# A change to a kernel

A Trainium2 kernel in raw Bass. Each change is traced through the code before it is run; then its result is given, and at the end why.

## The inputs

From the reference program:

~~~python
D_MODEL = 1024
BATCH = 1
SEQ = 1024
DEPTH = 2
DEC_BATCH = 8
DEC_SEQ = 8
PAST_LEN = 8192
PAGE_SIZE = 128
GLA_HEADS = 4
GLA_DK = 32
GLA_DV = 64
GLA_WIDTH = GLA_HEADS * GLA_DV
GLA_LOWRANK = 16
GLA_GATE_TAU = 16.0
GLA_CHUNK = 32
LRU_WIDTH = 256
LRU_BLOCKS = 4
LRU_BLOCK_W = LRU_WIDTH // LRU_BLOCKS
CONV_WIDTH = 4
LRU_C = 8.0
MLA_HEADS = 8
MLA_NOPE = 64
MLA_ROPE = 32
MLA_V = 64
MLA_WIDTH = MLA_HEADS * MLA_V
MLA_Q_LORA = 256
MLA_KV_LORA = 128
ROPE_THETA = 10000.0
ATTN_Q_BLOCK = 128
MIX_WIDTH = GLA_WIDTH + LRU_WIDTH + MLA_WIDTH
D_FF = -(-8 * D_MODEL // (3 * 256)) * 256
DEEPNORM_ALPHA = (2.0 * DEPTH) ** 0.25
DEEPNORM_BETA = (8.0 * DEPTH) ** -0.25
IN_SIZES = (GLA_HEADS * GLA_DK, GLA_HEADS * GLA_DK, GLA_WIDTH, GLA_WIDTH, GLA_LOWRANK,
            LRU_WIDTH, LRU_WIDTH, MLA_Q_LORA, MLA_KV_LORA, MLA_ROPE)
IN_COLS = sum(IN_SIZES)
kernel_name = 'hybrid_gla_rglru_mla_deepnorm_adaln_step'
~~~

The reference program's inputs, by name, type and shape:

~~~text
x_prompt: float32 [1, 1024, 1024]
x_sample: float32 [8, 8, 1024]
c_prompt: float32 [1, 1024]
c_sample: float32 [8, 1024]
state_gla: float32 [2, 8, 4, 32, 64]
state_lru: float32 [2, 8, 256]
state_conv: float32 [2, 8, 3, 256]
cache_ckv: float32 [2, 640, 128, 128]
cache_krope: float32 [2, 640, 128, 32]
page_table: int32 [8, 64]
ln_in_g: float32 [1024]
ln_in_b: float32 [1024]
w_ada: float32 [2, 1024, 6144]
b_ada: float32 [2, 6144]
w_in: float32 [2, 1024, 1712]
gla_w_gate: float32 [2, 16, 128]
gla_b_gate: float32 [2, 128]
gla_norm_g: float32 [2, 64]
lru_conv_w: float32 [2, 4, 256]
lru_conv_b: float32 [2, 256]
lru_w_a: float32 [2, 4, 64, 64]
lru_b_a: float32 [2, 256]
lru_w_x: float32 [2, 4, 64, 64]
lru_b_x: float32 [2, 256]
lru_lambda: float32 [2, 256]
mla_q_norm_g: float32 [2, 256]
mla_w_uq: float32 [2, 256, 8, 96]
mla_kv_norm_g: float32 [2, 128]
mla_w_uk: float32 [2, 128, 8, 64]
mla_w_uv: float32 [2, 128, 8, 64]
w_out: float32 [2, 1024, 1024]
ln1_g: float32 [2, 1024]
ln1_b: float32 [2, 1024]
ffn_w_gu: float32 [2, 1024, 5632]
ffn_w_down: float32 [2, 2816, 1024]
ln2_g: float32 [2, 1024]
ln2_b: float32 [2, 1024]
~~~

## The kernel

This version passes the check below. Parts that the changes do not touch are left out, as marked.

~~~python
from contextlib import ExitStack
import numpy as np
import concourse.bass as bass
from concourse import mybir
F32 = mybir.dt.float32
BF16 = mybir.dt.bfloat16
F32R = mybir.dt.float32r
I32 = mybir.dt.int32
ALU = mybir.AluOpType
ACT = mybir.ActivationFunctionType
AX = mybir.AxisListType
P = 128
# ... lines 13 to 19 left out
T = TP + TS
NBLK = 9
# ... lines 22 to 24 left out
H_GLA, DK, DV = 4, 32, 64
# ... lines 26 to 49 left out
C_CM, C_ONE, C_SM, C_RT, C_RC, C_CS, C_RM, C_SEL, C_II, C_N = 1164, 1292, 1420, 1932, 2220, 3308, 3820, 3828, 3837, 3901
def up(n):
    return -(-n // 32) * 32
def rows(blk):
    return P if blk < SMP else TS
def constants(n_phys):
# ... lines 56 to 60 left out
        same = t[:, None] // ch == t[None, :] // ch
# ... lines 62 to 68 left out
    for h in range(H_GLA):
        c[DK * h:DK * h + DK, C_BD + DV * h:C_BD + DV * h + DV] = 1.0
# ... lines 71 to 92 left out
def build(nc, a, out, n_phys):
    ctx = ExitStack()
    with ctx:
        base0 = -(-nc.sbuf_base // 64) * 64
        def at(name, off, shape, dt=F32):
            return nc.alloc_sbuf_tensor_at(name, shape, dt, offset=base0 + off)[:]
# ... lines 99 to 101 left out
        CST = at("consts", o_c, [P, C_N])
# ... lines 103 to 123 left out
        GQT = at("gqT", o, [P, T]); o += up(T * 4)
# ... lines 125 to 136 left out
        PSUM = ctx.enter_context(nc.psum_tensor("psum", [P, 8, 512], F32))
        def bank(i, n=1):
            return PSUM[:, i:i + n, :].rearrange("p b x -> p (b x)")
        ident = CST[:, C_ID:C_ID + P]
        ones = CST[:, C_ONE:C_ONE + P]
# ... lines 142 to 171 left out
        def bc(ap, n):
            return ap.unsqueeze(len(ap.shape)).to_broadcast(list(ap.shape) + [n])
# ... lines 174 to 222 left out
        def group_norm(name, zr, g_col, b_col, sh, sc, added, rows_at, back_psum):
# ... lines 224 to 245 left out
            def back(pe, g, c):
# ... lines 247 to 254 left out
                for blk in blks[g]:
                    r, t1 = rows(order[blk]), order[blk] * P - t0
                    ins = pe.transpose(back_psum(g, c)[:, t1:t1 + r],
                                       zr(blk)[0:r, c // 4, c % 4 * P:c % 4 * P + P], CST[0:r, C_ID:C_ID + r])
# ... lines 259 to 363 left out
        def of(name, at=None):
# ... lines 365 to 387 left out
        def ada_turn(pe, p):
            for m in (2 * p, 2 * p + 1):
                ins = pe.matmul(bank(7)[:, m * 9:m * 9 + 9], AEV[:, (m % 2) * P:(m % 2) * P + P],
                                CST[:, C_SEL:C_SEL + 9], start=True, stop=True)
# ... lines 392 to 431 left out
        def stage_in():
# ... lines 433 to 445 left out
            with nc.Block() as block:
# ... lines 447 to 497 left out
                def read(eng, par, g):
# ... lines 499 to 511 left out
                    else:
                        t0, w = GROUPS[n]
                        wp = min(t0 + w, TP) - t0
                        if i == 0:
                            ins = put(GQT[:, t0:t0 + w], ps[:, 0:w], DK ** -0.5)
# ... lines 517 to 564 left out
                def _(dve):
# ... lines 566 to 569 left out
                    def kr_rope():
                        v = CST[:, C_RT:C_RT + NBLK * 32].rearrange("p (b x) -> p b x", b=NBLK)
# ... lines 572 to 598 left out
                            ins = dve.scalar_tensor_tensor(dq, dq, RQ[:, 0, blk:blk + 1], GQ, ALU.mult, ALU.mult)
                            if blk == NBLK - 1:
                                ins.then_inc(s_mn, 1)
                    lk = chain(dve, "in_dve")
                    for k in range(KD):
                        dve.wait_ge(s_hh, k + 1)
                        dve.tensor_tensor(HIL[:, k].bitcast(F32R), HT[:, k], HIN[:, k], ALU.subtract).then_inc(s_hl, 1)
                        dve.wait_ge(s_bh, k + 1)
                        dve.tensor_tensor(WBL[:, k].bitcast(F32R), WBR[:, k], wbh(k), ALU.subtract).then_inc(s_bl, 1)
                    for k in range(KD):
                        dve.wait_ge(s_ah, k + 1)
                        dve.tensor_tensor(WAL[:, k].bitcast(F32R), WAR[:, k], WAH[:, k], ALU.subtract).then_inc(s_al, 1)
                    for g in range(len(items)):
                        if g == GT0 - 6:
                            split(0)
                        elif g >= GT0 and (g - GT0) % 3 == 0 and (g - GT0) // 3 + 1 < NT:
                            split((g - GT0) // 3 + 1)
                        if g % 2 == 1:
                            read(dve, 1, g)
                            latent_norm(g)
                @block.gpsimd
                def _(pool):
                    pool.memset(TOKB[TS:P, SMP, :], 0.0).then_inc(s_mz, 1)
                    pool.wait_ge(s_mz, 1)
                    pool.wait_ge(s_mm, GT0)
                    pool.memset(LXP[:, :, 0:3], 0.0)
        LR, XC = HT[:, 0:2], HT[:, 2:4]
        LA = at("lru_a", o_lxp, [P, 2, T])
        o = o_small
        WLRU = at("w_lru", o, [P, 2, 2, P]); o += up(4 * P * 4)
        CVS = at("conv_state", o, [P, 2, SB, 3]); o += up(2 * SB * 3 * 4)
        CVO = at("conv_new", o, [P, 2, 9, 3]); o += up(2 * 27 * 4 + 8)
        H0 = at("lru_h0", o, [P, 2, SB]); o += up(2 * SB * 4)
        HN = at("lru_hn", o, [P, 2, 9]); o += up(72 + 24)
        SPL = at("softplus", o, [P, 2, 2]); o += up(32)
        SP8 = at("softplus8", o, [P, 2]); o += up(32)
        assert o <= r1
        o = r2
        GB = at("log_forget", o, [P, NBLK, P]); o += up(NBLK * P * 4)
        o_gx = o
        GX = at("gla_tmp", o, [P, 5, H_GLA * DV]); o += up(5 * 256 * 4)
        GSQ = at("gla_squares", o_lxp, [P, 6, H_GLA * DV])
# ... lines 641 to 647 stand in the diff
        AM = at("gla_attn", o, [P, 2, H_GLA, P]); o += up(4096)
        SR = at("gla_state_ring", o, [P, 12, DV]); o += up(12 * DV * 4)
        SBD = at("gla_state_blocks", o, [P, 8, 256]); o += up(8 * 1024)
        SSC = at("gla_sample_states", o, [P, SB, DV]); o += up(SB * DV * 4)
        GLT = at("glrT", o, [LOWRANK + 1, T])
        WG = at("gla_w_gate", o + up(T * 4), [LOWRANK + 1, P])
        GN = at("gla_norm_g", o_small + 2880, [P, DV])
        assert o_small + 2880 + 256 <= r1
        LI = [at("lru_i_0", o, [P, T]), at("lru_i_1", o_gx, [P, T])]
        LV = [at("lru_inv_0", o, [P, T]), at("lru_inv_1", o_gx, [P, T])]
        Q2M = at("gla_q_by_seq", o, [P, SB, TS]); o += up(SB * TS * 4)
        K2M = at("gla_k_by_seq", o, [TS, SB, P]); o += up(SB * P * 4)
        GS = at("gla_rms", o, [P, NBLK * H_GLA]); o += up(NBLK * 16)
        assert o <= (end - 1024) // 32 * 32, (o, end)
        def stage_gla():
            s_in, s_si, s_out, s_z, s_g1 = sem("gla_in"), sem("gla_states_in"), sem("gla_stored"), sem("gla_zeroed"), sem("glrT_ones")
            s_li, s_st, s_cv = sem("lru_weights_in"), sem("conv_state_placed"), sem("conv_rows_kept")
            s_xc, s_g, s_r, s_sp, s_l, s_la, s_th, s_lv = (sem(x) for x in (
                "xc_ready", "lru_gate_in_psum", "lru_sigmoid_done", "softplus_done", "decay_log", "decay_exp", "lru_tanh",
                "lru_inverse"))
            s_lf, s_lq, s_ix, s_h, s_ge, s_hn, s_mx, s_ln, s_wg = (sem(x) for x in (
                "lru_factor", "lru_root", "lru_ix", "lru_h", "lru_gelu", "lru_last", "lru_mixed", "lru_log", "gate_weighted"))
            s_gt, s_gc, s_gp, s_a, s_ab = (sem(x) for x in (
                "glrT_in_psum", "glrT_copied", "gate_in_psum", "gate_abs_ln", "log_forget_ready"))
            s_cum, s_cl, s_e, s_f, s_at_, s_am, s_o, s_u, s_uh, s_s, s_bd = (sem(x) for x in (
                "cumulated", "clamped", "gla_exp", "gla_factors", "attn_in_psum", "attn_masked",
                "gla_o_in_psum", "update_in_psum", "update_half_in_psum", "states_ready", "state_blocks_ready"))
            s_oc, s_k2, s_n, s_sq, s_sw, s_og, s_t, s_tc, s_td = (sem(x) for x in (
                "gla_o_copied", "sample_factors", "gla_rms_sum", "gla_rms_root", "gate_silu", "gla_gated", "gla_turned",
                "gla_turn_read_act", "gla_turn_read_dve"))
            s_aw = [sem("w_ada_pair_0_in"), sem("w_ada_pair_1_in")]
            s_aa, s_ac, s_at, s_av = sem("ada_rows_in_psum"), sem("ada_rows_kept"), sem("ada_turned"), sem("ada_ready")
            s_az = sem("ada_bank_zero")
            pairs = range(M_G1 // 2 if layer[0] == DEPTH - 1 else 0, ADA_PAIRS)
            HALVES = [(0, 6), (6, NBLK)]
            turns = [(c, b0, b1) for b0, b1 in ((0, 4), (4, 6), (6, NBLK)) for c in range(2)]
            GCHUNKS = [(0, 4), (4, 8), (8, NBLK)]
            def chunks(blk):
                return P // GC if blk < SMP else SB
            def gate_rows(g):
                b0, b1 = GCHUNKS[g]
                return (P, (b1 - b0) * P) if g < 2 else (TS, P)
            with nc.Block() as block:
                @block.sync
                def _(sp):
                    sp.dma_start(CVS, of("conv_state")).then_inc(s_li, 16)
                    sp.dma_start(WG[0:LOWRANK], of("gla_w_gate")).then_inc(s_in, 16)
                    sp.dma_start(WG[LOWRANK:LOWRANK + 1], of("gla_b_gate")).then_inc(s_in, 16)
                    sp.dma_start(WLRU, of("w_lru")).then_inc(s_li, 16)
                    sp.dma_start(H0, of("lru_state")).then_inc(s_li, 16)
                    sp.dma_start(GN, of("gla_norm_g").partition_broadcast(P)).then_inc(s_si, 16)
                    sp.dma_start(SSC, of("gla_state")).then_inc(s_si, 16)
                    ada_load(sp, pairs, s_aw, s_aa)
                    sp.wait_ge(s_cv, 1)
                    sp.dma_start(of("conv_out"), CVO).then_inc(s_out, 16)
                    sp.wait_ge(s_hn, 1)
                    sp.dma_start(of("lru_out"), HN).then_inc(s_out, 16)
                    sp.wait_ge(s_s, SMP)
                    sp.dma_start(of("gla_prompt"), SR[:, 4 * SMP % 12]).then_inc(s_out, 16)
                    sp.wait_ge(s_s, NBLK)
                    sp.dma_start(of("gla_sample"), SSC).then_inc(s_out, 16)
                    sp.wait_ge(s_out, 64)
                @block.gpsimd
                def _(pool):
                    pool.memset(GLT, 1.0).then_inc(s_g1, 1)
                    pool.memset(TOKA[TS:P, SMP, :], 0.0).then_inc(s_z, 1)
                    pool.memset(OG[TS:P, SMP, :], 0.0).then_inc(s_z, 1)
# ... lines 715 to 721 stand in the diff
                    lk(pool.tensor_copy(LXS[:, 0, :, 0:3], CVS[:, 0, :, :]))
                    pool.tensor_copy(LXS[:, 1, :, 0:3], CVS[:, 1, :, :]).then_inc(s_st, 1)
                    for c in range(2):
                        lk(pool.tensor_copy(CVO[:, c, 0, :], LXP[:, c, TP:TP + 3]))
                        ins = pool.tensor_copy(CVO[:, c, 1:9, :], LXS[:, c, :, ST:ST + 3])
                        if c == 0:
                            lk(ins)
                    ins.then_inc(s_cv, 1)
                    for c in range(2):
                        pool.wait_ge(s_r, 6 * (c + 1))
                        pool.tensor_tensor(XC[:, c], LI[c], XC[:, c], ALU.mult).then_inc(s_ix, 1)
                    pool.wait_ge(s_sw, 1)
                    pool.wait_ge(s_si, 32)
                    gate = TOKA[:, :, 256:512].rearrange("p b (h v) -> p b h v", h=H_GLA)
                    for h in range(H_GLA):
                        ins = pool.tensor_tensor(gate[:, :, h, :], gate[:, :, h, :],
                                                 GN.unsqueeze(1).to_broadcast([P, NBLK, DV]), ALU.mult)
                    ins.then_inc(s_wg, 1)
                    for c in range(2):
                        pool.wait_ge(s_ge, c + 1)
                        pool.wait_ge(s_h, c + 1)
                        pool.wait_ge(s_hn, 1)
                        pool.tensor_tensor(XC[:, c], LG[:, c], XC[:, c], ALU.mult).then_inc(s_mx, 1)
                @block.tensor
                def _(pe):
                    for g, (b0, b1) in enumerate(GCHUNKS):
                        for b in range(b0, b1):
                            n = rows(b)
                            ins = pe.transpose(bank(g)[0:LOWRANK, (b - b0) * P:(b - b0) * P + n], TOKB[0:n, b, 0:LOWRANK],
                                               CST[0:n, C_ID:C_ID + n])
                        ins.then_inc(s_gt, 1)
                    pe.wait_ge(s_in, 32)
                    for g, (b0, b1) in enumerate(GCHUNKS):
                        pe.wait_ge(s_gc, g + 1)
                        for b in range(b0, b1):
                            n = rows(b)
                            ins = pe.matmul(bank(3 + g)[0:n, (b - b0) * P:(b - b0) * P + P], GLT[:, b * P:b * P + n], WG,
                                            start=True, stop=True)
                        ins.then_inc(s_gp, 1)
                    def cumulate(blk):
                        n, nch = rows(blk), chunks(blk)
                        cg, cl = (C_GP, C_LP) if blk < SMP else (C_GS, C_LS)
                        if blk:
                            pe.wait_ge(s_f, blk)
                        pe.matmul(bank(0)[:, 0:2 * n + nch], GB[0:n, blk, :], CST[0:n, cg:cg + 2 * n + nch],
                                  start=True, stop=True)
                        pe.matmul(bank(1)[0:n, 0:P], CST[0:n, cl:cl + n], GB[0:n, blk, :], start=True, stop=True)
                        pe.transpose(bank(1)[0:n, P:2 * P], GKT[:, blk * P:blk * P + n], ident).then_inc(s_cum, 1)
                    def attend(blk):
                        n = rows(blk)
                        pe.wait_ge(s_f, blk + 1)
                        if blk:
                            pe.wait_ge(s_s, blk)
                            pe.wait_ge(s_am, blk)
                        def update(c):
                            b = slice(GC * c, GC * c + GC)
                            for h in range(H_GLA):
                                k = slice(DK * h, DK * h + DK)
                                ins = pe.matmul(bank(4 + c % 2)[k, DV * (c // 2):DV * (c // 2) + DV], K2[b, blk % 2, k],
                                                TOKA[b, blk, DV * h:DV * h + DV], start=True, stop=True)
                            return ins
# ... lines 783 to 790 stand in the diff
                            update(3).then_inc(s_u, 1)
                            return
                        pe.wait_ge(s_k2, 1)
                        for b in range(SB):
                            for h in range(H_GLA):
                                k = slice(DK * h, DK * h + DK)
                                ins = pe.matmul(bank(4)[k, DV * b:DV * b + DV], K2M[:, b, k],
                                                TOKA[0:TS, SMP, DV * h:DV * h + DV], start=True, stop=True)
                        ins.then_inc(s_u, 1)
                    def output(blk):
                        n, nch = rows(blk), chunks(blk)
                        pe.wait_ge(s_am, blk + 1)
                        if blk:
                            pe.wait_ge(s_oc, blk)
                        for h in range(H_GLA):
                            pe.matmul(bank(3)[0:n, DV * h:DV * h + DV], AM[0:n, blk % 2, h, 0:n],
                                      TOKA[0:n, blk, DV * h:DV * h + DV], start=(h == 0), stop=True,
                                      skip_group_check=True)
                        pe.wait_ge(s_bd, blk + 1)
                        for c in range(nch):
                            if blk < SMP:
                                b = slice(GC * c, GC * c + GC)
                                ins = pe.matmul(bank(3)[b, 0:256], Q2[:, blk % 3, b], SBD[:, blk % 2 * 4 + c, :],
                                                start=False, stop=True, skip_group_check=True)
                            else:
                                ins = pe.matmul(bank(3)[0:n, 0:256], Q2M[:, c, :], SBD[:, c, :], start=False,
                                                stop=True, skip_group_check=True)
                        ins.then_inc(s_o, 1)
                    def turn(g):
                        c, b0, b1 = turns[g]
                        for b in range(b0, b1):
                            n = rows(b)
                            ins = pe.transpose(bank(g % 3)[:, (b - b0) * P:(b - b0) * P + n], OG[0:n, b, c * P:c * P + P],
                                               CST[0:n, C_ID:C_ID + n])
                        ins.then_inc(s_t, 1)
                    def lru_gates(c, w):
                        pe.wait_ge(s_xc, c + 1)
                        for i, (t0, n) in enumerate(GROUPS):
                            k = 6 * c + 3 * w + i
                            if k >= 4:
                                pe.wait_ge(s_r, k - 3)
                            pe.matmul(bank(2 + k % 4)[:, 0:n], WLRU[:, w, c, :], XC[:, c, t0:t0 + n],
                                      start=True, stop=True).then_inc(s_g, 1)
                    def pair(q):
                        ada_pair(pe, pairs, q, s_aw, s_ac, s_aa)
                    pe.wait_ge(s_az, 1)
                    pair(0)
                    pe.wait_ge(s_ab, len(GCHUNKS))
                    cumulate(0)
                    pe.wait_ge(s_li, 48)
                    pair(1)
                    pair(2)
                    for c in range(2):
                        for w in range(2):
                            lru_gates(c, w)
                            pair(3 + 2 * c + w)
                    for s in range(1, NBLK + 2):
                        if s < NBLK:
# ... lines 849 to 857 left out
                            output(s - 2)
                    pe.wait_ge(s_ac, len(pairs))
                    ada_turn(pe, pairs[-1]).then_inc(s_at, 1)
                    for g in range(len(turns)):
                        pe.wait_ge(s_og, 1 if g < 4 else 2)
                        if g >= 3:
                            pe.wait_ge(s_td if (g - 3) % 2 == 0 else s_tc, (g - 3) // 2 + 1)
                        turn(g)
                def turned(eng, copy, par, done):
                    for g in range(par, len(turns), 2):
                        c, b0, b1 = turns[g]
                        w = min(b1 * P, T) - b0 * P
                        eng.wait_ge(s_t, g + 1)
                        copy(HT[:, c, b0 * P:b0 * P + w], bank(g % 3)[:, 0:w]).then_inc(done, 1)
                @block.scalar
                def _(act):
                    lk = chain(act, "gla_act")
                    lk(act.activation(SPL[:, 0, :], PRM[:, Q_LAM:Q_LAM + 2], ACT.Abs))
                    act.wait_ge(s_g1, 1)
                    for g, (b0, b1) in enumerate(GCHUNKS):
                        w = min(b1 * P, T) - b0 * P
                        act.wait_ge(s_gt, g + 1)
                        act.copy(GLT[0:LOWRANK, b0 * P:b0 * P + w], bank(g)[0:LOWRANK, 0:w]).then_inc(s_gc, 1)
                    gx = GX.rearrange("p b x -> p (b x)")
                    def gate_tmp(g):
                        n, w = gate_rows(g)
                        return gx[0:n, GCHUNKS[g][0] * P:GCHUNKS[g][0] * P + w], bank(3 + g)[0:n, 0:w]
                    lk(act.activation(SPL[:, 0, :], SPL[:, 0, :], ACT.Exp, scale=-1.0))
                    for g in range(len(GCHUNKS)):
                        v, ps = gate_tmp(g)
                        act.wait_ge(s_gp, g + 1)
                        ins = act.activation(v, ps, ACT.Abs)
                    lk(ins)
                    for g in range(len(GCHUNKS)):
                        v, _ = gate_tmp(g)
                        ins = act.activation(v, v, ACT.Exp, scale=-1.0)
                    lk(ins)
                    for g in range(len(GCHUNKS)):
                        v, _ = gate_tmp(g)
                        act.activation(v, v, ACT.Ln, bias=1.0).then_inc(s_a, 1)
                    act.activation(SPL[:, 1, :], SPL[:, 0, :], ACT.Ln, bias=1.0).then_inc(s_sp, 1)
                    def blocks_of(blk):
# ... lines 900 to 906 stand in the diff
                            act.wait_ge(s_o, blk - 1)
                        for half in range(1 if blk < SMP else 2):
                            if blk == SMP:
                                act.wait_ge(s_o, SMP - 1 + half)
                            for h in range(H_GLA):
                                k = slice(DK * h, DK * h + DK)
                                if blk < SMP:
                                    ins = act.copy(SBD[k, blk % 2 * 4:blk % 2 * 4 + 4, DV * h:DV * h + DV],
                                                   SR[k, 4 * blk % 12:4 * blk % 12 + 4])
                                else:
                                    ins = act.copy(SBD[k, 4 * half:4 * half + 4, DV * h:DV * h + DV],
                                                   SSC[k, 4 * half:4 * half + 4])
                        ins.then_inc(s_bd, 1)
                    def exps(blk):
                        n, nch = rows(blk), chunks(blk)
                        x = EX[:, blk % 2]
                        if blk >= 2:
                            act.wait_ge(s_f, blk - 1)
                            act.wait_ge(s_s, blk - 1)
                        act.wait_ge(s_cum, blk + 1)
                        act.activation(x[:, 2, 0:n], bank(0)[:, n:2 * n], ACT.Exp)
                        act.activation(EG[:, blk % 2, 0:nch], bank(0)[:, 2 * n:2 * n + nch], ACT.Exp)
                        act.activation(x[0:n, 3, :], bank(1)[0:n, 0:P], ACT.Exp).then_inc(s_e, 1)
                        act.wait_ge(s_cl, blk + 1)
                        act.activation(x[:, 1, 0:n], x[:, 0, 0:n], ACT.Exp, scale=-1.0)
                        act.activation(x[:, 4, 0:n], x[:, 0, 0:n], ACT.Exp).then_inc(s_e, 1)
                    def sigmoids(c, w):
                        dst, b = ((LR[:, c], Q_BA), (LI[c], Q_BX))[w]
                        for i, (t0, n) in enumerate(GROUPS):
                            k = 6 * c + 3 * w + i
                            act.wait_ge(s_g, k + 1)
                            act.activation(dst[:, t0:t0 + n], bank(2 + k % 4)[:, 0:n], ACT.Sigmoid,
                                           bias=PRM[:, b + c:b + c + 1]).then_inc(s_r, 1)
                    def recurrence(s):
                        for c in range(2):
                            if s == 2:
                                act.wait_ge(s_l, c + 1)
                                act.wait_ge(s_cv, 1)
                                act.activation(LA[:, c], LR[:, c], ACT.Exp, scale=-1.0).then_inc(s_la, 1)
                            elif s == 3:
                                act.wait_ge(s_la, c + 1)
                                act.activation(LR[:, c], LR[:, c], ACT.Tanh).then_inc(s_th, 1)
# ... lines 949 to 960 left out
                        if s == 8:
                            act.wait_ge(s_z, 1)
# ... lines 963 to 976 left out
                        if s <= NBLK:
                            for q in range(2 * s + 5, min(2 * s + 7, len(pairs))):
                                if q % 2 == 0:
                                    blocks_of(s - 1)
                                kept(q)
                            if 2 * s + 6 >= len(pairs):
                                blocks_of(s - 1)
                        recurrence(s)
                    for i, (b0, b1) in enumerate(HALVES):
                        v = GS[:, H_GLA * b0:H_GLA * b1]
                        act.wait_ge(s_n, i + 1)
                        act.activation(v, v, ACT.Sqrt, scale=1.0 / DV, bias=EPS[:, 1:2]).then_inc(s_sq, 1)
                    turned(act, act.copy, 1, s_tc)
                @block.vector
                def _(dve):
                    lk = chain(dve, "gla_dve")
                    dve.memset(bank(6)[:, 0:256], 0.0).then_inc(s_az, 1)
                    def conv(c, sample):
                        y, ys = XC[:, c, 0:TP], XC[:, c, TP:T].rearrange("p (b t) -> p b t", b=SB)
                        for kk in range(4):
                            w = PRM[:, Q_CW + 4 * c + kk:Q_CW + 4 * c + kk + 1]
                            x, xs = LXP[:, c, kk:kk + TP], LXS[:, c, :, kk:kk + ST]
                            o_, i_ = (ys, xs) if sample else (y, x)
                            if kk == 0:
                                lk(dve.tensor_scalar(o_, i_, w, PRM[:, Q_CB + c:Q_CB + c + 1], ALU.mult, ALU.add))
                            else:
                                ins = dve.scalar_tensor_tensor(o_, i_, w, o_, ALU.mult, ALU.add)
                                if kk < 3:
                                    lk(ins)
                        ins.then_inc(s_xc, 1) if sample else lk(ins)
                    conv(0, False)
                    dve.wait_ge(s_st, 1)
                    conv(0, True)
                    gx, gb = GX.rearrange("p b x -> p (b x)"), GB.rearrange("p b x -> p (b x)")
                    for g, (b0, b1) in enumerate(GCHUNKS):
                        n, w = gate_rows(g)
                        dve.wait_ge(s_a, g + 1)
                        dve.scalar_tensor_tensor(gb[0:n, b0 * P:b0 * P + w], bank(3 + g)[0:n, 0:w], 0.0,
                                                 gx[0:n, b0 * P:b0 * P + w], ALU.min, ALU.subtract).then_inc(s_ab, 1)
                    dve.wait_ge(s_sp, 1)
                    lk(dve.tensor_scalar(SP8, PRM[:, Q_LAM:Q_LAM + 2], -1.0, 0.0, ALU.mult, ALU.max))
                    lk(dve.tensor_tensor(SP8, SP8, SPL[:, 1, :], ALU.add))
# ... lines 1019 to 1025 stand in the diff
                        dve.wait_ge(s_cum, blk + 1)
                        dve.wait_ge(s_e, 2 * blk + 1)
                        dve.tensor_scalar(x[:, 0, 0:n], bank(0)[:, 0:n], 40.0, -40.0, ALU.min, ALU.max).then_inc(s_cl, 1)
                        if blk >= 2:
                            dve.wait_ge(s_u, blk - 1)
                        if blk >= 3:
                            dve.wait_ge(s_o, blk - 2)
                        dve.tensor_tensor(Q2[:, blk % 3, 0:n], GQT[:, t0:t0 + n], x[:, 2, 0:n], ALU.mult)
                        ins = dve.tensor_tensor(K2[0:n, blk % 2, :], bank(1)[0:n, P:2 * P], x[0:n, 3, :], ALU.mult)
                        if blk == SMP:
                            lk(ins)
                            dve.tensor_tensor(Q2M, Q2[:, blk % 3, 0:n].unsqueeze(1).to_broadcast([P, SB, TS]),
                                              CST[:, C_CS:C_CS + 512].rearrange("p (b t) -> p b t", b=SB), ALU.mult)
                            dve.tensor_tensor(K2M, K2[0:TS, blk % 2, :].unsqueeze(1).to_broadcast([TS, SB, P]),
                                              bc(CST[0:TS, C_RM:C_RM + SB], P), ALU.mult).then_inc(s_k2, 1)
                    def second(blk):
                        n, t0 = rows(blk), blk * P
# ... lines 1043 to 1052 stand in the diff
                        dve.wait_ge(s_at_, blk + 1)
                        dve.tensor_tensor(AM[0:n, blk % 2, :, 0:n],
                                          bank(2)[0:n, 0:H_GLA * n].rearrange("s (h t) -> s h t", h=H_GLA),
                                          CST[0:n, cm:cm + n].unsqueeze(1).to_broadcast([n, H_GLA, n]),
                                          ALU.mult).then_inc(s_am, 1)
                    def states(blk):
                        dve.wait_ge(s_u, blk + 1)
                        if blk == SMP:
                            dve.wait_ge(s_bd, NBLK)
                            lk(dve.tensor_tensor(SSC, SSC, bc(EG[:, blk % 2, 0:SB], DV), ALU.mult))
                            dve.tensor_tensor(SSC, SSC, bank(4).rearrange("p (b v) -> p b v", b=SB),
                                              ALU.add).then_inc(s_s, 1)
                            return
                        if blk >= 2:
                            dve.wait_ge(s_bd, blk - 1)
                        for c in range(P // GC):
                            k = 4 * blk + c
                            ins = dve.scalar_tensor_tensor(SR[:, (k + 1) % 12, :], SR[:, k % 12, :], EG[:, blk % 2, c:c + 1],
                                                           bank(4 + c % 2)[:, DV * (c // 2):DV * (c // 2) + DV],
                                                           ALU.mult, ALU.add)
                            if c < P // GC - 1:
                                lk(ins)
                        ins.then_inc(s_s, 1)
                        dve.wait_ge(s_s, blk + 1)
                    def keep(blk):
                        n = rows(blk)
                        dve.wait_ge(s_o, blk + 1)
                        dve.tensor_copy(OG[0:n, blk, :], bank(3)[0:n, 0:256]).then_inc(s_oc, 1)
                    def squares(i):
                        b0, b1 = HALVES[i]
                        dve.wait_ge(s_oc, b1)
                        x = (GX if i else GSQ)[:, 0:b1 - b0, :]
                        if i == 0:
                            dve.wait_ge(s_hn, 1)
                        lk(dve.tensor_tensor(x, OG[:, b0:b1], OG[:, b0:b1], ALU.mult))
                        dve.tensor_reduce(GS[:, H_GLA * b0:H_GLA * b1], x.rearrange("p b (h v) -> p (b h) v", h=H_GLA),
                                          AX.X, ALU.add).then_inc(s_n, 1)
                    def gated(i):
                        b0, b1 = HALVES[i]
                        v = GS[:, H_GLA * b0:H_GLA * b1]
                        o4 = OG[:, b0:b1].rearrange("p b (h v) -> p (b h) v", h=H_GLA)
                        dve.wait_ge(s_sq, i + 1)
                        if i == 0:
                            dve.wait_ge(s_wg, 1)
                        lk(dve.reciprocal(v, v))
                        lk(dve.tensor_tensor(o4, o4, bc(v, DV), ALU.mult))
                        dve.tensor_tensor(OG[:, b0:b1], OG[:, b0:b1], TOKA[:, b0:b1, 256:512], ALU.mult).then_inc(s_og, 1)
                    def recurrence(s):
                        for c in range(2):
# ... lines 1102 to 1174 left out
        def stage_mla_prompt():
            s_inw, s_inv, s_inq = sem("w_uk_in"), sem("w_uv_in"), sem("w_uq_in")
            s_out, s_z = sem("mla_rows_stored"), sem("mla_zeroed")
# ... lines 1178 to 1219 left out
            with nc.Block() as block:
# ... lines 1221 to 1233 left out
                def _(pool):
                    lk = chain(pool, "mla_pool")
                    pool.memset(QRB, 0.0).then_inc(s_z, 2)
                    pool.wait_ge(s_z, 2)
# ... lines 1238 to 1241 left out
                    for n, i in enumerate(on_pool):
# ... lines 1243 to 1249 left out
                        if g == 2:
# ... lines 1251 to 1256 left out
                            ins.then_inc(s_z, 1)
                @block.tensor
                def _(pe):
                    for g, (kind, i, c) in enumerate(turns):
# ... lines 1261 to 1267 left out
                        elif kind == "k":
                            for x, b in enumerate(blocks(i)):
                                ins = pe.transpose(bank(g % 8)[0:ROPE, x * P:x * P + rows(b)], KRN[0:rows(b), b, :],
                                                   CST[0:rows(b), C_ID:C_ID + rows(b)])
                        else:
                            lo = B_KV if kind == "c" else B_DQ + c * P
                            for x, b in enumerate(blocks(i)):
                                ins = pe.transpose(bank(g % 8)[:, x * P:x * P + rows(b)], TOKB[0:rows(b), b, lo:lo + P],
                                                   CST[0:rows(b), C_ID:C_ID + rows(b)])
# ... lines 1277 to 1372 left out
                    pe.wait_ge(s_z, 2 + H)
# ... lines 1374 to 1451 left out
                def _(dve):
# ... lines 1453 to 1456 left out
                    def read(i):
# ... lines 1458 to 1473 left out
                        if hp >= 2 and n == 2:
                            dve.wait_ge(s_z, 2 + 2 * (hp - 1) + f)
                        dve.tensor_tensor(QT[64:96, s, t0:t0 + w], ps[64:96, 0:w],
                                          CST[64:96, C_RC + t0:C_RC + t0 + w], ALU.mult)
                        dve.tensor_tensor(RTMP[64:96, 0:w], ps[96:128, 0:w],
                                          CST[96:128, C_RC + t0:C_RC + t0 + w], ALU.mult).then_inc(s_pd, 1)
# ... lines 1480 to 1514 left out
                    dve.tensor_tensor(SNEW.rearrange("p b q -> p (b q)"), bank(7)[0:TS, :],
                                      CST[0:TS, C_SM:C_SM + 512], ALU.add).then_inc(s_nc, 1)
# ... lines 1517 to 1544 left out
        def stage_mla_sample():
# ... lines 1546 to 1553 left out
            s_f, s_fp, s_fw, s_fo, s_fk, s_w, s_wc = (sem(x) for x in (
# ... lines 1555 to 1566 left out
            with nc.Block() as block:
# ... lines 1568 to 1591 left out
                def _(pe):
# ... lines 1593 to 1605 left out
                    def scores(s):
# ... lines 1607 to 1612 left out
                        for i, (q, k) in enumerate(((QRH, R4H), (QRL, R4H), (QRH, R4L))):
                            for y in range(2):
                                r = slice(64 * y, 64 * y + 64)
# ... lines 1616 to 1646 left out
                    for b in range(SB):
                        ins = pe.transpose(bank(7)[0:TS, b * TS:b * TS + TS], SN2[:, b, :], CST[0:TS, C_ID:C_ID + TS])
# ... lines 1649 to 1666 left out
                    pe.wait_ge(s_f, 1)
                    pe.transpose(bank(1)[:, 0:SB], HMX[:, 2, :], CST[0:SB, C_ID:C_ID + SB]).then_inc(s_fp, 1)
                    pe.wait_ge(s_f, 2)
                    pe.matmul(bank(2)[0:64, 0:SB], CST[:, C_II:C_II + 64], FND[:, 1, :], start=True, stop=True)
                    pe.matmul(bank(2)[64:P, 0:SB], CST[:, C_II:C_II + 64], FND[:, 1, :], start=True,
                              stop=True).then_inc(s_fp, 1)
                    pe.wait_ge(s_f, 3)
                    for b in range(SB):
                        ins = pe.matmul(bank(5)[:, b * 64:b * 64 + 64], ACC[:, b, :], CST[:, C_II:C_II + 64],
# ... lines 1676 to 1729 left out
                def _(dve):
# ... lines 1731 to 1783 left out
                    dve.tensor_tensor(HMX[:, 2].rearrange("p (f q) -> p f q", f=2),
                                      HMX[:, 1, 0:64].unsqueeze(1).to_broadcast([SB, 2, 64]),
                                      HMX[:, 0].rearrange("p (f q) -> p f q", f=2), ALU.subtract).then_inc(s_f, 1)
                    dve.wait_ge(s_fw, 1)
                    dve.tensor_tensor(FND[:, 1, :], LTD, FND[:, 0, :], ALU.mult).then_inc(s_f, 1)
# ... lines 1789 to 1791 left out
                    dve.tensor_tensor(ACC, ACC, bc(FND[:, 0, :], L), ALU.mult).then_inc(s_f, 1)
# ... lines 1793 to 1903 left out
        def stage_out_ffn():
# ... lines 1905 to 1916 left out
            s_um, s_uh, s_ul = (sem(x) for x in ("ffn_act_ready", "ffn_act_rounded", "ffn_act_rest"))
# ... lines 1918 to 1935 left out
            with nc.Block() as block:
# ... lines 1937 to 2114 left out
                def _(act):
# ... lines 2116 to 2149 left out
                    def act_rounded(m, h):
# ... lines 2151 to 2153 left out
                        act.copy(UH[:, f, w * h:w * h + w].bitcast(F32R), UR[:, f, w * h:w * h + w]).then_inc(s_uh, 1)
# ... lines 2155 to 2272 left out
                def _(dve):
                    lk, lk2 = chain(dve, "out_dve"), chain(dve, "ffn_dve")
                    if final:
                        dve.tensor_tensor(GBD, ident.unsqueeze(1).to_broadcast([P, 16, P]), bc(PRM[:, Q_LN2G:Q_LN2G + 16], P),
# ... lines 2277 to 2331 left out
                    def tail_rest(h):
                        v = slice(4 * h, 4 * h + 4)
                        dve.wait_ge(s_dh, KD * (NQ - 1) + h + 1)
                        dve.tensor_tensor(WLL[:, v].bitcast(F32R), WLR[:, v], WLH[:, v], ALU.subtract).then_inc(s_dl, 1)
                    def act_rest(m, h):
                        w = HALVES[m // NF][0][1]
                        f, v = m - PAIRS[PART[m]][0], slice(w * h, w * h + w)
                        dve.wait_ge(s_uh, 2 * m + h + 1)
                        dve.tensor_tensor(UL[:, f, v].bitcast(F32R), UR[:, f, v], UH[:, f, v],
                                          ALU.subtract).then_inc(s_ul, 1)
                    def acts_rest(m):
                        f = m - PAIRS[PART[m]][0]
                        v = slice(0, 2 * HALVES[m // NF][0][1])
                        dve.wait_ge(s_uh, 2 * m + 2)
# ... lines 2346 to 2351 left out
                    def step(m, i):
# ... lines 2353 to 2372 left out
                        if i == 3:
                            dve.wait_ge(s_u3, m + 1)
                            dve.tensor_tensor(UTS[:, 2:4, 0:w], p.unsqueeze(1).to_broadcast([P, 2, w]), UTS[:, 1:4:2, 0:w],
# ... lines 2376 to 2551 left out
        def stage_start():
# ... lines 2553 to 2556 left out
            s_eps, s_cv, s_cp, s_ct, s_z = (sem(x) for x in (
# ... lines 2558 to 2573 left out
            with nc.Block() as block:
                @block.sync
                def _(sp):
                    sp.dma_start(CROW, a["c_rows"]).then_inc(s_cr, 16)
                    sp.dma_start(CST[:, 0:P], a["consts"][:, 0:P]).then_inc(s_id, 16)
# ... lines 2579 to 2582 left out
                    sp.dma_start(CST[:, C_SEL:C_N], a["consts"][:, C_SEL:C_N]).then_inc(s_sel, 16)
# ... lines 2584 to 2589 left out
                    sp.dma_start(CST[:, P:C_SEL], a["consts"][:, P:C_SEL]).then_inc(s_rest, 16)
# ... lines 2591 to 2624 left out
                def _(pe):
                    pe.wait_ge(s_id, 16)
                    pe.wait_ge(s_cv, 1)
                    for c in range(KD):
                        ins = pe.transpose(bank(4)[:, c * 9:c * 9 + 9], SROW[:, c * P:c * P + P], CST[0:9, C_ID:C_ID + 9])
                    ins.then_inc(s_cp, 1)
                    pe.wait_ge(s_ct, 1)
                    pe.wait_ge(s_z, 1)
# ... lines 2633 to 2637 left out
                    def back(g):
# ... lines 2639 to 2642 left out
                        for t in range(t0, t0 + w, P):
                            r_ = min(P, t0 + w - t)
                            ins = pe.transpose(back_bank(g)[:, t - t0:t - t0 + r_], Z[0:r_, t // P, c * P:c * P + P],
                                               CST[0:r_, C_ID:C_ID + r_])
# ... lines 2647 to 2654 left out
                    for j in range(NA1):
                        pe.wait_ge(s_row, j + 1)
                        for m in range(4 * j, 4 * j + 4):
                            ins = pe.matmul(bank(4)[:, m * 9:m * 9 + 9], AV1[:, j, (m % 4) * P:(m % 4) * P + P],
                                            CST[:, C_SEL:C_SEL + 9], start=True, stop=True)
                    ins.then_inc(s_done, 1)
                @block.vector
                def _(dve):
# ... lines 2663 to 2665 left out
                    dve.memset(bank(0, NA1), 0.0).then_inc(s_z, 1)
# ... lines 2667 to 2713 left out
                    dve.tensor_copy(BC, CST[:, C_CM:C_CM + P])
# ... lines 2715 to 2722 left out
def kernel(**inputs):
# ... lines 2724 to 2799 left out
    gla_s = np.moveaxis(g["gla_sample"], 2, 1).reshape(DEPTH, SB, H_GLA, DK, DV)
    return (
        g["y_prompt"][None], g["y_sample"].reshape(SB, ST, D),
        g["gla_prompt"].reshape(DEPTH, 1, H_GLA, DK, DV), gla_s,
# ... lines 2804 to 2807 left out
~~~

## The check

Each version is built for the chip and then run in the instruction-level simulator with its race detector on. The run must end, and the outputs must be finite and agree with the reference within bounds. A version can fail by a data race, a semaphore race, a deadlock, NaN or inf, wrong values, a read of memory that it has not written, or a refusal by the build. The simulator fills memory that was never written with NaN and refuses most reads of bytes that still belong to an earlier tile.

## Change 1, to the kernel above

~~~diff
--- before.py
+++ after.py
@@ -641,7 +641,7 @@
         OG = at("gla_o", o, [P, NBLK, H_GLA * DV]); o += up(NBLK * 256 * 4)
         EX = at("gla_exps", o, [P, 2, 5, P]); o += up(10 * P * 4)
         EG = at("gla_chunk_decay", o, [P, 2, 8]); o += up(64)
-        QB = at("gla_q_blocks", o, [P, 2, H_GLA, P]); o += up(1024 * 4)
+        QP = at("gla_q_prime", o, [P, 2, P]); o += up(1024)
         KP = at("gla_k_prime", o, [P, 2, P]); o += up(1024)
         Q2 = at("gla_q_inter", o, [P, 3, P]); o += up(1536)
         K2 = at("gla_k_inter", o, [P, 2, P]); o += up(1024)
@@ -715,7 +715,6 @@
                     pool.wait_ge(s_g1, 1)
                     pool.wait_ge(s_z, 2)
                     pool.memset(SR[:, 0, :], 0.0)
-                    pool.memset(QB, 0.0).then_inc(s_z, 1)
                     pool.memset(SBD, 0.0).then_inc(s_z, 1)
                     pool.wait_ge(s_li, 48)
                     lk = chain(pool, "lru_pool")
@@ -783,8 +782,11 @@
                         if blk < SMP:
                             update(0)
                             update(1).then_inc(s_uh, 1)
-                        pe.matmul(bank(2)[0:n, 0:H_GLA * n].rearrange("s (h t) -> s h t", h=H_GLA), KP[:, blk % 2, 0:n],
-                                  QB[:, blk % 2, :, 0:n], start=True, stop=True).then_inc(s_at_, 1)
+                        for h in range(H_GLA):
+                            k = slice(DK * h, DK * h + DK)
+                            ins = pe.matmul(bank(2)[0:n, h * n:h * n + n], KP[k, blk % 2, 0:n], QP[k, blk % 2, 0:n],
+                                            start=True, stop=True)
+                        ins.then_inc(s_at_, 1)
                         if blk < SMP:
                             pe.wait_ge(s_uh, blk + 1)
                             update(2)
@@ -900,7 +902,7 @@
                         if blk < SMP:
                             act.wait_ge(s_s, blk + 1)
                         if blk == 0:
-                            act.wait_ge(s_z, 4)
+                            act.wait_ge(s_z, 3)
                         if blk == SMP:
                             act.wait_ge(s_si, 32)
                         elif blk >= 2:
@@ -1019,7 +1021,7 @@
                     lk(dve.tensor_scalar(SP8, SP8, LRU_C, None, ALU.mult))
                     conv(1, False)
                     conv(1, True)
-                    dve.wait_ge(s_z, 4)
+                    dve.wait_ge(s_z, 3)
                     def first(blk):
                         n, t0 = rows(blk), blk * P
                         x = EX[:, blk % 2]
@@ -1043,10 +1045,7 @@
                         x = EX[:, blk % 2]
                         dve.wait_ge(s_e, 2 * blk + 2)
                         dve.tensor_tensor(KP[:, blk % 2, 0:n], GKT[:, t0:t0 + n], x[:, 1, 0:n], ALU.mult)
-                        for h in range(H_GLA):
-                            b = slice(DK * h, DK * h + DK)
-                            ins = dve.tensor_tensor(QB[b, blk % 2, h, 0:n], GQT[b, t0:t0 + n], x[b, 4, 0:n], ALU.mult)
-                        ins.then_inc(s_f, 1)
+                        dve.tensor_tensor(QP[:, blk % 2, 0:n], GQT[:, t0:t0 + n], x[:, 4, 0:n], ALU.mult).then_inc(s_f, 1)
                     def mask(blk):
                         n = rows(blk)
                         cm = C_MP if blk < SMP else C_MS
~~~

### Trace

1. The hunks in order:
   - Memory map: `QB` [P, 2, 4, P], 4096 bytes, becomes `QP` [P, 2, P], 1024 bytes. Every buffer of this stage placed after it at the running offset `o` moves down 3072 bytes.
   - Pool: `memset(QB)` with its `s_z` increment goes.
   - PE: one K=128 matmul into bank 2 becomes four K=32 matmuls, one per head, into bank 2. `s_at_` is incremented on the last.
   - ScalarE in `blocks_of`: `s_z` 4 becomes 3.
   - VectorE before `first`: `s_z` 4 becomes 3.
   - VectorE in `second`: four per-quadrant writes to `QB` become one write to `QP`, incrementing `s_f`.

2. Space and addresses. `o += up(1024)` matches 2 × 128 × 4 bytes. The region shrinks, so `assert o <= (end - 1024) // 32 * 32` is easier to meet. The shift of 3072 is a multiple of 32 and 64, so alignment is kept. `GLT`, `LI[0]`, `LV[0]` and `Q2M` all start at the same `o` as before relative to each other, and `LI[1]` and `LV[1]` stay at `o_gx`, ahead of the change. `GLT` is 1088 × 4 = 4352 bytes, with `WG` directly after it. No relative overlap changes. What earlier stages leave in those bytes is written afresh here: `pool.memset(GLT, 1.0)`, the `WG` and `SSC` loads, and the `SBD` memset.

3. `s_z` counts. Is 3 the right total? Pool increments for `TOKA`, `OG` and `SBD`: 1, 2, 3. Its own `pool.wait_ge(s_z, 2)` still precedes the `SR` memset. ScalarE and VectorE waiting for 3 wait for the `SBD` memset, the last one. Does that also cover `pool.memset(SR[:, 0, :], 0.0)`, which has no increment? It is issued immediately before `SBD` on the Pool queue. Each Q7 core runs instructions in strict order on its own 16 partitions, and `SBD` finishes only when all eight cores have finished, so every core has done `SR` by then. The ScalarE wait `act.wait_ge(s_z, 1)` at s == 8 is met by the first increment. No wait is left above the total.

4. Who writes `QP` before PE reads it? `second(blk)` writes `QP[:, blk % 2, 0:n]` on all 128 partitions from `GQT` and `x[:, 4, 0:n]`, after `dve.wait_ge(s_e, 2 * blk + 2)`. For blk 0 that is slot 0, n = 128; for blk 4 slot 0; for blk 8 slot 0, n = 64. PE reads `QP[k, blk % 2, 0:n]` after `pe.wait_ge(s_f, blk + 1)`. Each written column is the one read, so no zeros are needed. The `KP` write precedes it on VectorE, as it preceded the `QB` writes; VectorE is strict FIFO. `s_f` still rises by one per block.

5. Reuse of `QP`. Slot 0 is rewritten by block 2 after block 0's scores. `first(2)` waits `s_u` >= 1, and block 0's `update(3).then_inc(s_u, 1)` is issued after the four score matmuls. Matmuls complete in program order, so that count covers them. For block 8 it waits `s_u` >= 7, which covers block 6. The exact call order around `second` is partly left out, but the guard printed in `first` suits the slot.

6. Arithmetic. Old: block-diagonal `QB` times full `KP` gave, for head h, the sum over partitions 32h to 32h+31. New: the slices `k` of `KP` and `QP` give the same sum. The output is `bank(2)[0:n, h * n:h * n + n]`, at n = 128 columns 0, 128, 256, 384, ending at 512, one full bank; at n = 64 it ends at 256. This is the layout that `mask` reads. Each matmul has `start=True`, which clears has_written bits of the bank but leaves data, and none accumulates, so finished heads survive in values.

7. Legality of operands. Start partitions are 0, 32, 64, 96 for both operands, and both are fp32 in SBUF. `update(3)` already reads `K2[96:128, ...]` as a K=32 operand, so that height and start build. `KP[k, ...]` has up to 128 columns, within the stationary limit.

8. Concurrency of the four new matmuls. The operand's start partition selects the row tile: h = 0 uses row group 0, h = 1 row group 1, and so on to 3. The Trainium skill's TensorE page says matmuls in distinct row groups run concurrently, starting about 4 ns apart, while each streams 128 columns. So is there anything that keeps h = 0's write out of bank 2 while h = 1 writes? Between the four calls the loop holds no wait and no increment; only the last gets `s_at_`. In-order completion does not stop the overlap.

9. Is overlap into one bank allowed? All four outputs cover partitions 0:128 of bank 2 (0:64 for block 8), so the same quadrants at different columns. The Trainium skill's PSUM page states that different row tiles may not access the same bank at the same time, that software must synchronize them, and that measured writes of this kind into one bank × quadrant raise `PSUM_COLLISION` at 4 or more fp32 columns. Disjoint columns do not help, as the conflict is per bank × quadrant. Here each writes 128 columns.

10. Does the rest of the kernel treat this as a hazard? In `update(c)`, row tile c goes to `bank(4 + c % 2)`: tile 0 to bank 4, tile 1 to bank 5. Then `update(1).then_inc(s_uh, 1)` and `pe.wait_ge(s_uh, blk + 1)` stand before `update(2)`, which returns to bank 4 from row tile 2. That is PE waiting on its own semaphore precisely where a bank is revisited from another row tile. The four heads inside one `update(c)` share a row tile and differ in output quadrant, so they need nothing. In `output`, operands cover all rows `Q2[:, ...]`. The new loop has the pattern that `s_uh` separates, without a separation.

11. Neighbours on PE. `update(1)` uses row tile 1 into bank 5, and the score loop uses bank 2, so those do not meet. After the loop `update(2)` writes bank 4, after `s_uh`. The old score matmul spanned all row groups, a single instruction, so bank 2 never had two row tiles before. The first hit is block 0: h = 0 and h = 1 into bank 2. It is repeated by every block.

12. Ranking. No fault was found in semaphores, space, initialization or values. The unordered writes of different row tiles into bank 2 are met in block 0, on every schedule, before anything downstream reads. The forecast is a PSUM bank conflict between TensorE writes, reported as a data race. The remaining doubt is whether the detector models row tile overlap, which the otherwise idle `s_uh` wait suggests.

Verdict before the run: it fails with a data race (chance of passing: 10 in 100).

### Result

The version failed with a data race.

~~~text
PsumBankConflict: PSUM bank conflict (core 0): PE WRITE(psum) and the earlier PE WRITE(psum) both use PSUM bank 2, partitions 0-31, and nothing orders them: the earlier instruction is PE instruction #1115 and engine PE is only synchronized with PE instructions through #1093. PSUM collision: two Tensor Engine matmuls from different row tiles (stationary operands at SBUF partitions 0 and 32, tiling mode 32x128) write the same PSUM bank quadrant (partitions 0-127 and 0-127) without ordering. The PE array runs different row tiles of one tiling mode concurrently; on trn2 this is NRT error 1004 (PSUM_COLLISION) at 4 or more fp32 columns per matmul and silently wrong sums at 1-2 columns.
Prior Instruction I-2204 :  PE Matmult out=[dt.float32@psum_set+1024:[[4096, 128], [1, 128]]] in=[dt.float32@gla_q_prime_117_set:[[256, 32], [1, 128]], dt.float32@gla_k_prime_118_set:[[256, 32], [1, 128]]] start_tensor_calc=True stop_tensor_calc=True tile_size=(32, 128) tile_position=(0, 0) 
Current Instruction I-2205 :  PE Matmult out=[dt.float32@psum_set+1152:[[4096, 128], [1, 128]]] in=[dt.float32@gla_q_prime_117_set+8192:[[256, 32], [1, 128]], dt.float32@gla_k_prime_118_set+8192:[[256, 32], [1, 128]]] start_tensor_calc=True stop_tensor_calc=True tile_size=(32, 128) tile_position=(32, 0) 
~~~

## Trying a fix

Steps 8 to 11 already found this fault. I-2204 and I-2205 are heads 0 and 1, at `psum_set+1024` and `+1152`, stationary partitions 0 and 32. Each head must finish before the next writes bank 2, so `s_at_` can count heads and `mask` can wait for all four.

~~~diff
--- before.py
+++ after.py
@@ -785,7 +785,8 @@
                         for h in range(H_GLA):
                             k = slice(DK * h, DK * h + DK)
-                            ins = pe.matmul(bank(2)[0:n, h * n:h * n + n], KP[k, blk % 2, 0:n], QP[k, blk % 2, 0:n],
-                                            start=True, stop=True)
-                        ins.then_inc(s_at_, 1)
+                            if h:
+                                pe.wait_ge(s_at_, H_GLA * blk + h)
+                            pe.matmul(bank(2)[0:n, h * n:h * n + n], KP[k, blk % 2, 0:n], QP[k, blk % 2, 0:n],
+                                      start=True, stop=True).then_inc(s_at_, 1)
                         if blk < SMP:
                             pe.wait_ge(s_uh, blk + 1)
@@ -1050,5 +1051,5 @@
                         n = rows(blk)
                         cm = C_MP if blk < SMP else C_MS
-                        dve.wait_ge(s_at_, blk + 1)
+                        dve.wait_ge(s_at_, H_GLA * (blk + 1))
                         dve.tensor_tensor(AM[0:n, blk % 2, :, 0:n],
                                           bank(2)[0:n, 0:H_GLA * n].rearrange("s (h t) -> s h t", h=H_GLA),
~~~

Heads 1 to 3 each wait for the preceding head's completion, and the next block's head 0 already waits through `s_am`. The total is 36 after nine blocks, matching `mask`'s last wait. The new risk is the changed count: a left-out wait on `s_at_` would be too weak, although the printed reader of bank 2 is `mask` alone. The buffer guards and space traced earlier are unchanged, so a pass is likely. Chance of passing: 88 in 100.

The patched version passed the check.

The run confirms that the checker accepts the waits between heads; the patched version was not run on a chip. The patch cures the fault and keeps the small `QP`, but gives up all overlap among the four heads. "the printed reader of bank 2 is `mask` alone" is false: `sigmoids` reads `bank(2 + k % 4)`, `turned` reads `bank(g % 3)`. That no left-out line waits on `s_at_` was a guess.

## Why change 1 failed

The deciding rule is that different row tiles may not write one PSUM bank quadrant at the same time; it is in the Trainium skill's PSUM page and in the message. Before the change, one K = 128 matmul over all row groups wrote the scores. Both sources give error 1004 at four or more columns; these matmuls have 128, or 64 in the last block, so a chip would be harmed too (not run).

The trace in hindsight. The forecast was right, by the right cause. Steps 8 and 9 decided it, and step 10 supported it with the existing `s_uh` wait before `update(2)`.

Step 11 says "bank 2 never had two row tiles before". The old score matmul alone does not show that: `turn(5)` writes bank 2 from 128-row operands for blocks 6 and 7, then a 64-row one for block 8. Those operands all start at partition 0, so they are not different row tiles of one tiling mode, which is what the message reports. The narrower fact is that the old score was a single instruction per block. Step 10 is also too broad in saying that the operands in `output` cover all rows: `Q2[:, ...]` and `Q2M[:, ...]` do, but for block 8 `AM[0:n, ...]` and `TOKA[0:n, ...]` cover only 64 partitions. Step 9's "each writes 128 columns" holds for blocks 0 to 7; in block 8 each writes 64. None of these affects the forecast.

Step 5 rested partly on the left-out call order around `second`; the patched version passed with that slot reuse unchanged. The failing run settles step 12's doubt: the checker does model row tile overlap.

To carry over. When one full-height matmul is split into matmuls on 32-partition slices of the contraction, check that slices starting at different partitions write different PSUM banks or quadrants, or have a completion wait or an explicit drain between them; disjoint columns and in-order completion do not suffice.
